# A change to a kernel

A Trainium2 kernel in raw Bass. Each change is traced through the code before it is run; then its result is given, and at the end why.

## The inputs

From the reference program:

~~~python
D_MODEL = 1024
BATCH = 1
SEQ = 512
DEPTH = 1
N_META = 16
D_MIX = 2 * D_MODEL
D_SSD = D_MIX // 2
SSD_HEAD_DIM = 64
SSD_HEADS = D_SSD // SSD_HEAD_DIM
SSD_GROUPS = 2
SSD_HEADS_PER_GROUP = SSD_HEADS // SSD_GROUPS
SSD_STATE = 128
SSD_CONV = 4
SSD_CHUNK = 256
D_XBC = D_SSD + 2 * SSD_GROUPS * SSD_STATE
D_S5 = D_MIX - D_SSD
S5_GROUP_WIDTH = 16
S5_GROUPS = D_S5 // S5_GROUP_WIDTH
S5_STATE = 64
D_FF = 4 * D_MODEL
D_IN_PROJ = D_SSD + D_XBC + SSD_HEADS + D_S5
NORM_EPS = 1e-5
DT_MIN = 0.001
DT_MAX = 0.1
_first_inputs = first_inputs
_narrow_inputs = first_inputs
DEPTH_2 = 2
CTX_LEN = 256
GRID_W = 64
CONV_DIM = 512
CONV_K = 31
NA_HEADS = 8
HEAD_DIM = 64
NA_DIM = NA_HEADS * HEAD_DIM
NA_KH_MAX = 8
NA_KW = 16
ROPE_THETA = 10000.0
FFN_DIM = 2816
FFN_CONV_K = 3
N_BRANCH = 2
EPS = 1e-6
GLU_END = 2 * CONV_DIM
QKV_END = GLU_END + 3 * NA_DIM
IN_DIM = QKV_END + N_BRANCH * D_MODEL
_drawn_inputs = setup_inputs
def setup_inputs(seed=0):
    out = dict(first_inputs(seed))
    for name, value in second_inputs(seed + 1).items():
        if name != "x":
            out[name + "_2"] = value
    return out
def setup_inputs(seed=0):
    import zlib
    import numpy as np
    out = dict(_drawn_inputs(seed))
    spreads = {}
    factors = {'lam_re': 6.675,
     'ctx_2': 2.748,
     'norm1_g_2': 8.0,
     'conv_dw_b_2': 8.0,
     'conv_ln_g_2': 8.0,
     'conv_ln_b_2': 8.0,
     'na_rpb_2': 8.0,
     'norm2_g_2': 6.392,
     'ffn_dw_b_2': 6.896,
     'final_norm_g_2': 2.837}
    for name, (base, spread) in spreads.items():
        noise = np.random.default_rng([zlib.crc32(name.encode()), seed]).standard_normal(out[name].shape)
        drawn = base * np.exp(spread * noise) if base else spread * noise
        out[name] = jnp.asarray(drawn.astype(out[name].dtype))
    for name, factor in factors.items():
        out[name] = (out[name] * factor).astype(out[name].dtype)
    return out
~~~

## The kernel

This version passes the check below. Parts that the changes do not touch are left out, as marked.

~~~python
import math
import numpy as np
import concourse.bass as bass
import concourse.mybir as mybir
from concourse.alu_op_type import AluOpType as ALU
F32 = mybir.dt.float32
F32R = mybir.dt.float32r
ACT = mybir.ActivationFunctionType
AX = mybir.AxisListType
P = 128
DM = 1024
NT = DM // P
# ... lines 13 to 21 left out
LB = 8
NB = TM // LB
# ... lines 24 to 31 left out
CHUNKS2 = [(0, 8), (8, 8), (16, 6)]
GW, GH = 64, 8
NEG = -1e30
ROUND = 12582912.0
TWO_PI_HI, TWO_PI_LO = 6.28125, 2 * math.pi - 6.28125
R = 4
CREDIT = 4
# ... lines 39 to 44 stand in the diff
MIX = {2: (4, 0), 3: (5, 1)}
VEC = {}
def vec_layout():
    at = 0
    for name, n in ([("g_mix", 8), ("cw0", 12), ("cw1", 12), ("cw2", 12), ("cw3", 12), ("cb", 12),
                     ("dtb", 1), ("alog", 1), ("dskip", 8), ("g_ssd", 8), ("b_glu", 16), ("g_s5", 8),
                     ("g_mlp", 8), ("g_final", 8), ("gf2", 8), ("c", 16), ("eps5", 1), ("eps6", 1), ("halfpi", 1), ("one", 1)]
# ... lines 52 to 60 left out
class Steps:
    def __init__(self, sem, names, first=0):
        self.sem, self.names, self.n = sem, names, len(names)
        self.first, self.taken = first, 0
    def part(self, passes):
# ... lines 66 to 68 left out
    def credit(self, eng):
        eng.nop().then_inc(self.sem, CREDIT * self.n)
    def past(self, step, i=0, back=0):
        return (i + (self.first + CREDIT - back)) * self.n + self.names.index(step) + 1
def build(nc, A, out):
    base, K = 16640, 1024
    def at(name, shape, offset, dt=F32):
        assert base + offset + int(np.prod(shape[1:])) * 4 <= 229368, name
        return nc.alloc_sbuf_tensor_at(name, shape, dt, offset=base + offset, align_bytes=4)
    def sem(name):
        return nc.alloc_semaphore(name)
    def steps(name, *names):
        s = Steps(sem(name), names)
        every_steps.append(s)
        return s
    every_steps = []
    wraw = at("wraw", [P, R, 8, P], 0)
    whi = at("whi", [P, R, 8, P], 16 * K, F32R)
    wlo = at("wlo", [P, R, 8, P], 32 * K, F32R)
    O_H, O_HC, O_X = 48 * K, 64 * K, 72 * K
    res = at("res", [P, NT, SEQ], O_H)
    resc = at("resc", [P, NT, CTX], O_HC)
# ... lines 91 to 94 left out
    O_HL = O_HH + 16 * K
    hhi = at("hhi", [P, NT, SEQ], O_HH, F32R)
    hlo = at("hlo", [P, NT, SEQ], O_HL, F32R)
    O_C = O_HL + 16 * K
# ... lines 99 to 101 left out
    O_M = O_V + NVEC * 4
    mod = at("mod", [P, 2, 48, 2], O_M)
    cs = at("cs", [P, 8, 2], O_M + 768)
    gm = at("gm", [P, 2, 2, 8, 2], O_M + 832)
    O_KC = O_M + 832 + 256
    kctx = at("kctx", [P, 4, CTX], O_KC)
    vctx = at("vctx", [P, 2, CONV], O_KC + 4 * K)
    SC = O_KC + 8 * K
    ps = nc.alloc_psum_tensor("ps", [P, 8, 512], F32)
# ... lines 111 to 118 left out
    def col(name, k=0):
        return vec[:, bass.ds(VEC[name][0] + k, 1)]
    def colr(name, n, k=0):
        return vec[:, VEC[name][0] + k:VEC[name][0] + k + n]
    landed = [sem(f"w_landed{s}") for s in range(R)]
    hi_done = [sem(f"w_hi{s}") for s in range(R)]
    lo_done = [sem(f"w_lo{s}") for s in range(R)]
    unit_done = [sem(f"unit_done{s}") for s in range(R)]
    acc_free = [sem(f"acc_free{s}") for s in range(R)]
    s_in = sem("inputs_landed")
    s_cst = sem("const_landed")
# ... lines 130 to 135 stand in the diff
        else:
            with eng.Fori(0, n) as i:
                body(i)
    def acc(s, T):
        return ps[:, 2 * s, 0:T] if T <= 512 else ps[:, 2 * s:2 * s + 2, 0:HALF]
    def flat(ap, T):
        return ap if T <= 512 else ap.rearrange("p (a b) -> p a b", a=2)
    def split_hi(act, g, i=0, rb=0):
# ... lines 144 to 150 stand in the diff
        if g >= N_UNITS:
            return
        s, rnd = slot(g, i, rb)
        pool.wait_ge(hi_done[s], rnd + 1)
        pool.tensor_tensor(wlo[:, s], wraw[:, s], whi[:, s].bitcast(F32), ALU.subtract).then_inc(lo_done[s], 1)
    def pool_units(pool, U, n, per=4):
        def body(i):
            for j in range(per):
                split_lo(pool, U + j + R, i, per // R)
        loop(pool, n, body)
    def act_units(act, U, n, per=4):
        def body(i):
            for j in range(per):
                split_hi(act, U + j + R, i, per // R)
# ... lines 165 to 171 stand in the diff
        for kt in range(nk):
            if ready is not None:
                ready(kt)
            first, end = kt == 0, kt == nk - 1
            if dual:
                parts = [(s + R * (kt // 4), 0, T)]
                first, end = kt % 4 == 0, kt % 4 == 3
# ... lines 179 to 183 left out
        last.then_inc(unit_done[s], 1)
    def read_out(g, i=0, rb=0, back=0):
        return slot(g, i, rb)[1] + 2 - back
    def all_freed(eng, U):
        for s in range(R):
            eng.wait_ge(acc_free[s], (U - 1 - s) // R + 2 if U > s else 1)
    NS = SC + 32 * K
# ... lines 191 to 194 left out
    n_sq, n_acc, n_sum, n_root, n_t, n_hi, n_lo, n_fin = (
        steps("norm_square", "sq"), steps("norm_squares_added", "acc"), steps("norm_sum", "sum"),
        steps("norm_root", "root"), steps("norm_scaled", "t"), steps("norm_hi", "hi"),
        steps("norm_lo", "lo"), steps("norm_in_place", "fin"))
    def norm_act(act, n, src, T, eps, ready=None, split=True, shift=None, dst=None):
        for kt in range(NT):
# ... lines 201 to 224 left out
        for kt in range(NT):
# ... lines 226 to 246 left out
        for kt in range(NT):
# ... lines 248 to 268 left out
    uT = at("uT", [P, NT, TM], SC)
    xbc = at("xbc", [P, XBC_TILES, NCH * CHUNK], SC + 4 * NT * TM)
# ... lines 271 to 277 left out
    s_conv = steps("conv", "conv")
    s_cz = sem("conv_pads_zero")
    s_dta, s_dtd = steps("dt_scalar", "exp", "ln"), steps("dt_vector", "absneg", "dt")
    s_xbc = steps("xbc_ready", "x")
    def proj_pe(pe):
# ... lines 283 to 285 left out
        for kt in range(NT):
# ... lines 287 to 290 left out
        loop_u(U_Z, 2, SEQ, N_META)
    def proj_act(act):
        def u_body(i):
            for j in range(4):
                s, rnd = slot(U_U + j, i, 1)
                act.wait_ge(unit_done[s], rnd + 2)
# ... lines 297 to 299 left out
        s, rnd = slot(U_DT)
        act.wait_ge(unit_done[s], rnd + 2)
# ... lines 302 to 309 left out
        def x_body(i):
            for j in range(4):
                m = i * 4 + j
                s, rnd = slot(U_XBC + j, i, 1)
                act.wait_ge(unit_done[s], rnd + 2)
# ... lines 315 to 320 left out
        def z_body(i):
            for j in range(4):
                s, rnd = slot(U_Z + j, i, 1)
                act.wait_ge(unit_done[s], rnd + 2)
                act.activation(zs[:, i * 4 + j], acc(s, SEQ), ACT.Silu).then_inc(acc_free[s], 1)
                split_hi(act, U_Z + j + R, i, 1)
        loop(act, 2, z_body)
    def proj_dve(dve):
# ... lines 329 to 343 left out
        def body(i):
            for j in range(4):
                m = i * 4 + j
                dve.wait_ge(acc_free[(U_XBC + j) % R], read_out(U_XBC + j, i, 1))
                dve.wait_ge(s_xbc.sem, s_xbc.past("x", m, 2))
                o = cac[:, j % 2]
                dve.tensor_scalar(o, cin[:, j % 2, 0:TM], col("cw0", m), col("cb", m), ALU.mult, ALU.add)
                for k in range(1, 4):
                    dve.drain()
                    ins = dve.scalar_tensor_tensor(o, cin[:, j % 2, k:k + TM], col(f"cw{k}", m), o, ALU.mult, ALU.add)
# ... lines 354 to 380 stand in the diff
                g = colr(f"n{k + 1}{l}", 8).unsqueeze(2).to_broadcast([P, 8, 2])
                dve.tensor_scalar(gm[:, l, k], mod[:, l, off:off + 8], 1.0, None, ALU.add)
                dve.drain()
                ins = dve.tensor_tensor(gm[:, l, k], gm[:, l, k], g, ALU.mult)
        ins.then_inc(s_ad, 1)
    Y = at("Y", [P, NT, NCH * CHUNK], O_HC)
    XS = O_X + 12288
    xc = at("xc", [P, XBC_TILES, CHUNK], XS)
    xdt = at("xdt", [P, 16, HEAD], XS + 6144)
    xe = at("xe", [P, 16, HEAD], XS + 10240)
    btok = at("btok", [P, 2, STATE], XS + 14336)
    cbm = at("cbm", [P, 2, CHUNK], XS + 15360)
    st = at("st", [P, 16, HEAD], XS + 16384)
    wd = at("wd", [P, 16, CHUNK], O_H)
    ce = at("ce", [P, 16, CHUNK], O_H + 8 * K)
    eb = at("eb", [P, 16, CHUNK], O_HH)
    d_v = steps("ssd_vector", "xc", "bt", "xdt", "dl", "xe", "wm", "yo", "state")
    d_p = steps("ssd_tensor", "xt", "bt", "bc", "y", "st")
    d_a = steps("ssd_scalar", "e", "w", "dte")
# ... lines 400 to 405 stand in the diff
            for m in range(8):
                last = pe.transpose(ps[:, m // 4, (m % 4) * P:(m % 4 + 1) * P], xc[:, m], ident)
            last.then_inc(d_p.sem, 1)
            for g in range(2):
                pe.transpose(ps[:, 2, g * P:(g + 1) * P], xc[:, 8 + g], ident)
            for k in range(2):
                pe.transpose(ps[:, 2, 256 + 16 * k:272 + 16 * k], ads[:, k], ident[0:16, 0:16])
            for g in range(2):
                last = pe.matmul(ps[:, 3, g * P:(g + 1) * P], xc[:, 8 + g], xc[:, 10 + g], start=True, stop=True)
            last.then_inc(d_p.sem, 1)
            for h in range(16):
                last = pe.matmul(bc[:, h], ident[0:16, h:h + 1].to_broadcast([16, P]), ads[:, 0], start=True, stop=True)
            last.then_inc(d_p.sem, 1)
            pe.wait_ge(d_v.sem, d_v.past("wm", c))
            pe.wait_ge(d_g.sem, d_g.past("ce", c))
            for h in range(16):
                o = ps[64 * (h % 2):64 * (h % 2) + 64, h // 8, (h // 2 % 4) * P:(h // 2 % 4 + 1) * P]
                pe.matmul(o, xdt[:, h], wd[:, h], start=True, stop=False)
                last = pe.matmul(o, st[:, h], ce[:, h], start=False, stop=True)
            last.then_inc(d_p.sem, 1)
            for g in range(2):
                last = pe.matmul(ps[:, 2 + g], btok[:, g], xe[:, 8 * g:8 * g + 8].rearrange("p a b -> p (a b)"),
                                 start=True, stop=True)
            last.then_inc(d_p.sem, 1)
        loop(pe, NCH, body)
    def ssd_act(act):
        def body(c):
            act.wait_ge(d_p.sem, d_p.past("bc", c))
            act.wait_ge(d_v.sem, d_v.past("state", c, 1))
            act.activation(eb[:, :], bc, ACT.Exp).then_inc(d_a.sem, 1)
            act.wait_ge(d_v.sem, d_v.past("dl", c))
            act.activation(wd[:, :], wd[:, :], ACT.Exp).then_inc(d_a.sem, 1)
            act.activation(dte[:, :], dte[:, :], ACT.Exp).then_inc(d_a.sem, 1)
        loop(act, NCH, body)
    def ssd_pool(pool):
        def body(c):
            pool.wait_ge(d_a.sem, d_a.past("e", c))
            pool.wait_ge(d_v.sem, d_v.past("xc", c))
            pool.wait_ge(d_p.sem, d_p.past("y", c, 1))
            for g in range(2):
                h = slice(8 * g, 8 * g + 8)
                ins = pool.tensor_tensor(ce[:, h], eb[:, h], xc[:, 10 + g].unsqueeze(1).to_broadcast([P, 8, CHUNK]), ALU.mult)
# ... lines 448 to 453 stand in the diff
            t = bass.ds(c * CHUNK, CHUNK)
            dve.wait_ge(d_p.sem, d_p.past("y", c, 1))
            dve.wait_ge(d_g.sem, d_g.past("ce", c, 1))
            dve.tensor_copy(ads[:, :], ad[:, :, t])
            dve.tensor_copy(xc[:, :], xbc[:, :, t]).then_inc(d_v.sem, 1)
            dve.drain()
            dve.wait_ge(d_p.sem, d_p.past("bt", c))
# ... lines 461 to 491 left out
        all_freed(dve, U_OUT1)
        dve.tensor_tensor(Y[:, :, CHUNK:], Y[:, :, CHUNK:], zs[:, :], ALU.mult).then_inc(s_yg.sem, 1)
        dve.drain()
    s_yg = steps("ssd_gated", "gated")
# ... lines 496 to 501 left out
    def add_dve(dve, U, n, dst, T, gate=None):
        def body(i):
            for j in range(4):
                s, rnd = slot(U + j, i, 1)
                dve.wait_ge(unit_done[s], rnd + 2)
                m = i * 4 + j
                d = dst[:, m, 0:T]
                if gate is None:
                    ins = dve.tensor_tensor(d, d, ps[:, s, 0:T], ALU.add)
                else:
                    ins = dve.scalar_tensor_tensor(d, ps[:, s, 0:T], gate(m), d, ALU.mult, ALU.add)
                ins.then_inc(acc_free[s], 1)
        loop(dve, n, body)
        dve.drain()
    Z1, Z2, ZB = O_HC, SC + 4 * NT * TM, O_KC
# ... lines 517 to 519 left out
    bat = at("bat", [P, 2, 4, P], Z1 + 30208)
# ... lines 521 to 525 left out
    u2 = at("u2", [P, 8, LB, 16], Z2 + 2112)
    u3 = at("u3", [P, 8, NB], Z2 + 6208)
# ... lines 528 to 533 left out
    ka = at("ka", [16, 8, LB, 16], Z2 + 20320)
    bc5 = at("bc5", [P, 4, NPAIR, 16], Z2 + 24416)
    d5 = at("d5", [16, S5_G], Z2 + 32608)
    dd = at("dd", [16, 8, 16], Z2 + 32864)
    yg = at("yg", [P, SEQ], Z2 + 11488)
    y2 = at("y2", [P, LB, 8, 16], Z2 + 2112)
    assert Z2 + 33376 + base <= 229368
# ... lines 541 to 547 stand in the diff
    LR, LI, LS, X1, X8, TH, NN, RR, CN, SN, MG, M8, DEN, AM, CR, CI, Q1, Q2 = range(18)
    E8 = 18
    def q(k):
        return pm[:, k]
    def tt(dve, o, a, b, op):
        dve.tensor_tensor(o, a, b, op)
        dve.drain()
# ... lines 555 to 571 left out
    def s5_param_dve(dve):
        dve.wait_ge(s_5in, 48)
        s, rnd = slot(U_OUT1 + 7)
        dve.wait_ge(unit_done[s], rnd + 2)
# ... lines 576 to 640 left out
    def s5_dve(dve):
        def body(i):
            pr = bass.ds(i * 4, 4)
            dve.drain()
            dve.wait_ge(f_p.sem, f_p.past("yt", i, 1))
# ... lines 646 to 665 left out
            ins.then_inc(f_v.sem, 1)
            dve.drain()
            dve.wait_ge(f_p.sem, f_p.past("u2", i))
            dve.tensor_copy(u2[0:NB].rearrange("p g k h -> p k g h"),
                                    ps[0:NB, 4:6].rearrange("p a (k g h) -> p (a k) g h", k=4, g=8)).then_inc(f_v.sem, 1)
            dve.wait_ge(f_p.sem, f_p.past("k", i))
            dve.wait_ge(f_d, (i + 1) * 128)
            dve.tensor_tensor(dd[:, :], ident[0:16, 0:16].unsqueeze(1).to_broadcast([16, 8, 16]),
                              d5[:, bass.ds(i * 8, 8)].unsqueeze(2).to_broadcast([16, 8, 16]), ALU.mult)
            dve.tensor_copy(ka[:, :], ps[0:16, 2:4].rearrange("p a (g k h) -> p (a g) k h", g=4, k=8))
            dve.drain()
            dve.tensor_tensor(ka[:, :, 0], ka[:, :, 0], dd[:, :], ALU.add).then_inc(f_v.sem, 1)
# ... lines 678 to 680 left out
            dve.wait_ge(f_p.sem, f_p.past("w", i))
# ... lines 682 to 687 left out
            dve.tensor_tensor(td, wr, ei, ALU.mult).then_inc(f_v.sem, 1)
# ... lines 689 to 700 left out
            dve.drain()
            n = NB - 1
            dve.tensor_tensor(spv[:, 0, :, 1:], ta[:, :, 0:n], tb[:, :, 0:n], ALU.subtract)
            dve.tensor_tensor(spv[:, 1, :, 1:], tc[:, :, 0:n], td[:, :, 0:n], ALU.add).then_inc(f_v.sem, 1)
            dve.drain()
            dve.wait_ge(f_p.sem, f_p.past("y", i))
            dve.tensor_copy(y2[0:NB].rearrange("p k g h -> p g k h"),
# ... lines 708 to 713 stand in the diff
        pe.wait_ge(s_m0, 1)
        all_freed(pe, U_GLU)
        def body(i):
            pe.wait_ge(f_a.sem, f_a.past("us", i))
            pe.wait_ge(f_v.sem, f_v.past("rot", i, 1))
            for k in range(LB):
                kk = LB - 1 - k
                last = pe.transpose(ps[0:NB, 4 + kk // 4, (kk % 4) * P:(kk % 4 + 1) * P], us[:, k::LB], ident)
            last.then_inc(f_p.sem, 1)
            pe.wait_ge(f_v.sem, f_v.past("ba", i))
# ... lines 724 to 727 left out
            last.then_inc(f_p.sem, 1)
            pe.wait_ge(f_v.sem, f_v.past("ka", i, 1))
# ... lines 730 to 734 left out
            last.then_inc(f_p.sem, 1)
            pe.wait_ge(f_v.sem, f_v.past("u2s", i))
            pe.wait_ge(f_v.sem, f_v.past("y2s", i, 1))
            for g in range(8):
                last = pe.transpose(ps[:, 6 + g // 4, (g % 4) * NB:(g % 4 + 1) * NB],
                                    u2[0:NB, g].rearrange("p k h -> p (k h)"), ident[0:NB, 0:NB])
            last.then_inc(f_p.sem, 1)
            pe.wait_ge(f_a.sem, f_a.past("u3", i))
            for p in range(4):
                for r in range(2):
                    for g in range(2):
# ... lines 746 to 751 stand in the diff
                o = ps[0:NB, 6 + p // 2, (p % 2) * 256:(p % 2 + 1) * 256]
                for r in range(2):
                    pe.matmul(o, spv[:, r, p], cab[:, r, p, :, 1:9].rearrange("p g k h -> p g (k h)"), start=r == 0, stop=False)
# ... lines 755 to 765 stand in the diff
        def body(i):
            act.wait_ge(f_p.sem, f_p.past("u2", i, 1))
            act.activation(us[:, :], uT[:, i], ACT.Copy).then_inc(f_a.sem, 1)
            act.wait_ge(f_p.sem, f_p.past("bat", i))
            act.activation(bat[:, :], ps[:, 0:2].rearrange("p r (q m) -> p r q m", q=4), ACT.Copy).then_inc(f_a.sem, 1)
            act.wait_ge(f_p.sem, f_p.past("u3", i))
            act.wait_ge(f_p.sem, f_p.past("y", i, 1))
            act.activation(u3[:, :].rearrange("p (a g) c -> p a (g c)", a=2),
                                   ps[:, 6:8, 0:4 * NB], ACT.Copy).then_inc(f_a.sem, 1)
            act.wait_ge(f_v.sem, f_v.past("ka", i))
            act.wait_ge(f_p.sem, f_p.past("y", i, 1))
            for k in range(LB):
                r0 = 16 * (LB - 1 - k)
                act.dma_start(mt[r0:r0 + 16, :, 16 * k:], ka[:, :, 0:LB - k].rearrange("p g k h -> p g (k h)")).then_inc(f_d, 16)
            act.wait_ge(f_p.sem, f_p.past("yt", i))
            act.wait_ge(f_v.sem, f_v.past("lo", i, 1))
            for b in range(2):
                ins = act.activation(yg[:, :].rearrange("p (c k) -> p k c", k=LB)[:, 4 * b:4 * b + 4],
                                     ps[:, b, 0:4 * NB].rearrange("p (k c) -> p k c", k=4)[:, :, NB0:], ACT.Gelu)
            ins.then_inc(f_a.sem, 1)
            act.drain()
            act.activation(hhi[:, i], yg[:, :], ACT.Copy).then_inc(f_a.sem, 1)
        loop(act, NT, body)
    def s5_ready(pe):
        return lambda kt: pe.wait_ge(f_v.sem, f_v.past("lo", kt))
    sgl = at("sgl", [P, 2, SEQ], SC + 16 * K)
    s5o = at("s5o", [P, NT, SEQ], SC)
    def pairs_pe(pe, U, n, xh, xl, T):
        loop(pe, n, lambda i: [pe_unit(pe, U + j, i, 1, xh, xl, T) for j in range(4)])
    def glu_act(act):
        act.wait_ge(f_v.sem, f_v.past("lo", NT - 1))
        def body(i):
            for j in range(2):
                split_hi(act, U_GLU + 2 * j + R, i, 1)
                s, rnd = slot(U_GLU + 2 * j + 1, i, 1)
                act.wait_ge(unit_done[s], rnd + 2)
                act.wait_ge(acc_free[(U_GLU + 2 * j) % R], read_out(U_GLU + 2 * j, i, 1, 1))
                act.activation(sgl[:, j], ps[:, s, :], ACT.Sigmoid, bias=col("b_glu", i * 2 + j + 8)).then_inc(acc_free[s], 1)
                split_hi(act, U_GLU + 2 * j + 1 + R, i, 1)
        loop(act, 4, body)
    def glu_dve(dve):
        def body(i):
            for j in range(2):
                s, rnd = slot(U_GLU + 2 * j, i, 1)
                dve.wait_ge(unit_done[s], rnd + 2)
                dve.wait_ge(acc_free[(U_GLU + 2 * j + 1) % R], read_out(U_GLU + 2 * j + 1, i, 1))
                ins = dve.scalar_tensor_tensor(s5o[:, i * 2 + j], ps[:, s, :], col("b_glu", i * 2 + j), sgl[:, j], ALU.add, ALU.mult)
                ins.then_inc(acc_free[s], 1)
            dve.drain()
        loop(dve, 4, body)
    rl = at("rl", [P, 2, SEQ], SC)
    m_v, m_h, m_l = steps("mlp_square", "v"), steps("mlp_hi", "hi"), steps("mlp_lo", "lo")
    rv = at("rv", [P, 2, SEQ], SC + 4 * K)
# ... lines 819 to 827 left out
        for kt in range(NT):
            normed("mlp")(pe)(kt)
        loop(pe, 4, chunk)
    def mlp_act(act):
        act.wait_ge(n_hi.sem, n_hi.past("hi", hi_before[NORM["mlp"]] + NT - 1))
        def chunk(c):
            for m in range(8):
                s, rnd = slot(U_FF + m, c, 4)
                act.wait_ge(unit_done[s], rnd + 2)
# ... lines 837 to 845 left out
    def mlp_dve(dve):
        def chunk(c):
# ... lines 848 to 855 left out
            for m in range(8):
                s, rnd = slot(U_FF + 8 + m, c, 4)
                dve.wait_ge(unit_done[s], rnd + 2)
# ... lines 859 to 862 left out
    qT = at("qT", [P, 4, SEQ], SC)
    kT = at("kT", [P, 4, 6 * P], SC + 8 * K)
    vT = at("vT", [P, 6, CONV], SC + 20 * K)
    pex = at("pex", [P, 2, SEQ], O_HH)
    pT = at("pT", [P, 2, SEQ], O_HH + 4 * K)
    osb = at("osb", [P, 4, CONV], SC + 40 * K + 768)
    sm = at("sm", [P, 3, 2], SC + 48 * K + 768)
    biasb = at("biasb", [P, 2, 4, 2 * P], O_HH + 8 * K)
    qst = at("qst", [P, SEQ], O_HL + 8 * K)
    kst = at("kst", [P, 6 * P], O_HL + 10 * K)
    kcs = at("kcs", [P, CTX], O_HL + 13 * K)
    raw = at("raw", [P, 2, SEQ], O_HL + 8 * K)
    rt = at("rt", [P, 2, SEQ], O_HL + 12 * K)
    vraw = at("vraw", [P, 2, SEQ], O_HH + 8 * K)
    ub = at("ub", [P, 4, SEQ + 2 * PADT], SC + 32 * K)
    co = at("co", [P, 4, SEQ], O_HH)
    cn = at("cn", [P, 4, SEQ], SC + 32 * K)
    gs = at("gs", [P, 2, SEQ], O_HH + 8 * K)
    mhi = at("mhi", [P, NT, SEQ], SC, F32R)
    mlo = at("mlo", [P, NT, SEQ], SC + 16 * K, F32R)
    gt = at("gt", [P, 2 * NT, SEQ], SC)
    mv = at("mv", [P, 2, SEQ], SC + 40 * K)
    fa = at("fa", [P, 2, 2, SEQ], SC)
    fs = at("fs", [P, 2, 2, SEQ], SC + 8 * K)
    lsq = at("lsq", [P, 4, SEQ], SC + 40 * K)
    lmu = at("lmu", [P, SEQ], O_HL)
    lrs = at("lrs", [P, SEQ], O_HL + 2 * K)
    s_bias = sem("attn_bias_landed")
    shared = {}
    U_KV = N_B1 + 2 * N_LAYER
    class Pass:
        def __init__(self, key, layer, lat, U):
# ... lines 895 to 900 left out
            def s(name, *names, passes):
                if name not in shared:
                    shared[name] = steps(name, *names)
                return shared[name].part(passes if full or name[:3] in ("qk_", "v_r", "v_t", "v_d") else 0)
# ... lines 905 to 917 left out
            self.f_a, self.f_v, self.f_h = (s("ffn_a", "a", "g", passes=22), s("ffn_v", "h", "lo", passes=22),
# ... lines 919 to 921 left out
        def gain(self, k):
            return lambda kt: gm[:, self.l, k, kt, self.ci:self.ci + 1]
        def modv(self, part):
            return lambda kt: mod[:, self.l, bass.ds(part * 8 + kt, 1), self.ci]
# ... lines 926 to 933 left out
        for kt in range(NT):
# ... lines 935 to 961 left out
    def inproj_act(act, p, glu=True):
        T = p.T
        if glu:
            def gb(i):
                for j in range(2):
                    m = i * 2 + j
                    split_hi(act, p.U + 2 * j + R, i, 1)
                    s, rnd = slot(p.U + 2 * j + 1, i, 1)
                    act.wait_ge(unit_done[s], rnd + 2)
# ... lines 971 to 974 left out
            def qb(i):
                for j in range(4):
                    s, rnd = slot(p.U + 8 + j, i, 1)
                    act.wait_ge(unit_done[s], rnd + 2)
# ... lines 979 to 985 left out
        else:
            for j in range(4):
                s, rnd = slot(p.U + j)
                act.wait_ge(unit_done[s], rnd + 2)
# ... lines 990 to 995 left out
        for j in range(4):
            s, rnd = slot(Uv + j)
            act.wait_ge(unit_done[s], rnd + 2)
# ... lines 999 to 1004 left out
    def inproj_dve(dve, p, glu=True):
        T = p.T
        if glu:
            dve.memset(ub[:, :, 0:PADT], 0.0)
            dve.memset(ub[:, :, PADT + T:2 * PADT + T], 0.0)
            def gb(i):
                for j in range(2):
                    m = i * 2 + j
                    s, rnd = slot(p.U + 2 * j, i, 1)
                    dve.wait_ge(unit_done[s], rnd + 2)
# ... lines 1015 to 1018 left out
        if p.lat:
            for part, dst in ((0, qT), (1, kT)):
                def qb(j2, part=part, dst=dst):
                    for jj in range(2):
                        j = j2 * 2 + jj
                        m = part * 4 + j
# ... lines 1025 to 1028 left out
                        if part == 0:
# ... lines 1030 to 1063 left out
    def conv_dve(dve, p):
# ... lines 1065 to 1068 left out
        def tap(k):
            for m in range(4):
                o = co[:, m, 0:T]
                dve.scalar_tensor_tensor(o, ub[:, m, bass.ds(k + 1, T)], col(f"dw{l}", k * 4 + 4 + m), o, ALU.mult, ALU.add)
# ... lines 1073 to 1081 left out
        ins = dve.tensor_tensor(cn_(p), co[:, :, 0:T], ps[:, 7, 0:T].unsqueeze(1).to_broadcast([P, 4, T]), ALU.subtract)
# ... lines 1083 to 1120 left out
    def attn_pe(pe, p):
        nj, W, nb = attn(p)
        n = 2 * nj
        all_freed(pe, p.U + 20)
        def body(hp):
# ... lines 1126 to 1144 left out
            def values(u):
# ... lines 1146 to 1148 left out
                for b in range(nb):
                    c = bass.ds(hp * P + 64 * h, 64)
# ... lines 1151 to 1172 left out
    def attn_act(act, p):
# ... lines 1174 to 1176 left out
        def body(hp):
            if p.lat:
                act.wait_ge(p.a_max.sem, p.a_max.past("max", hp * n, 1))
                act.dma_start(biasb[:, :], A["attn_bias"][p.l, hp]).then_inc(s_bias, 16)
            def exps(u):
                act.wait_ge(p.a_max.sem, p.a_max.past("max", hp * n + u))
                act.wait_ge(p.a_out.sem, p.a_out.past("out", hp * n + u, 2))
                act.activation(pex[:, u % 2, 0:W], ps[:, 4 + u % 2, 0:W], ACT.Exp, bias=sm[:, 0, u % 2:u % 2 + 1],
                               accum_out=sm[:, 1, u % 2:u % 2 + 1]).then_inc(p.a_exp.sem, 1)
            exps(0)
            for u in range(n):
                if u + 1 < n:
                    exps(u + 1)
                act.wait_ge(p.a_turn.sem, p.a_turn.past("turned", hp * n + u))
                act.wait_ge(p.a_pv.sem, p.a_pv.past("values", hp * n + u, 2))
                act.activation(pT[:, u % 2, 0:W], ps[:, 6 + u % 2, 0:W], ACT.Copy).then_inc(p.a_pt.sem, 1)
# ... lines 1193 to 1198 left out
    def attn_dve(dve, p):
        nj, W, nb = attn(p)
        n = 2 * nj
        def body(hp):
# ... lines 1203 to 1218 left out
            def outp(u):
# ... lines 1220 to 1224 left out
                dve.tensor_scalar(osb[:, j, bass.ds(hp * P + 64 * h, 64)], ps[:, u % 2, 0:64],
# ... lines 1226 to 1244 left out
    def gates_act(act, p):
        def body(i):
            for j in range(4):
                s, rnd = slot(p.U + 20 + j, i, 1)
                act.wait_ge(unit_done[s], rnd + 2)
                act.activation(gt[:, i * 4 + j, 0:p.T], ps[:, s, 0:p.T], ACT.Sigmoid).then_inc(acc_free[s], 1)
                split_hi(act, p.U + 20 + j + R, i, 1)
# ... lines 1252 to 1256 left out
        def body(i):
            for j in range(4):
                m = i * 4 + j
                split_hi(act, p.U + 36 + j + R, i, 1)
                act.wait_ge(p.m_v.sem, p.m_v.past("v", m))
                act.activation(mhi[:, m, 0:p.T], mv[:, j % 2, 0:p.T], ACT.Copy).then_inc(p.m_h.sem, 1)
        loop(act, 2, body)
    def merge_dve(dve, p):
        T = p.T
        all_freed(dve, p.U + 36)
        def body(i):
            for j in range(4):
                m = i * 4 + j
                s, rnd = slot(p.U + 36 + j, i, 1)
                dve.wait_ge(unit_done[s], rnd + 2)
                gc, ga = gt[:, m, 0:T], gt[:, m + NT, 0:T]
                dve.tensor_tensor(gc, ps[:, s, 0:T], gc, ALU.mult)
                dve.tensor_tensor(ga, ps[:, s + R, 0:T], ga, ALU.mult).then_inc(acc_free[s], 1)
                dve.drain()
                v = mv[:, j % 2, 0:T]
                dve.tensor_tensor(v, gc, ga, ALU.add).then_inc(p.m_v.sem, 1)
                dve.wait_ge(p.m_h.sem, p.m_h.past("hi", m))
                dve.tensor_tensor(mlo[:, m, 0:T], v, mhi[:, m, 0:T].bitcast(F32), ALU.subtract).then_inc(p.m_v.sem, 1)
        loop(dve, 2, body)
    def ffn_units(p):
        U = p.U + 52
# ... lines 1283 to 1285 left out
    def ffn_pe(pe, p):
        n1 = p.norm(1)
        for kt in range(NT):
            pe.wait_ge(n_lo.sem, n_lo.past("lo", hi_before[n1] + kt))
        for U, D, t0, n in ffn_units(p):
            loop(pe, n // 2, lambda i: [pe_unit(pe, U + j, i, 1, xhi, xlo, p.T) for j in range(4)])
            for kt in range(n):
                pe.wait_ge(p.f_v.sem, p.f_v.past("lo", t0 + kt))
            loop(pe, 2, lambda i: [pe_unit(pe, D + j, i, 1, hhi, hlo, p.T, n) for j in range(4)])
    def ffn_act(act, p):
        T, l = p.T, p.l
        for U, D, t0, n in ffn_units(p):
            def body(i):
                for j in range(2):
                    t = i * 2 + (t0 + j)
                    for k, name in enumerate("ag"):
                        s, rnd = slot(U + 2 * j + k, i, 1)
                        act.wait_ge(unit_done[s], rnd + 2)
                        act.wait_ge(p.f_v.sem, p.f_v.past("h", t, 2))
                        act.activation(fa[:, j, k, 0:T], ps[:, s, 0:T], ACT.Identity,
                                                 scale=col(f"fw1{l}", t + 22 * k), bias=col(f"fb{l}", t + 22 * k)).then_inc(p.f_a.sem, 1)
                        split_hi(act, U + 2 * j + k + R, i, 1)
                    act.wait_ge(acc_free[(U + 2 * j + 1) % R], read_out(U + 2 * j + 1, i, 1))
                    act.activation(fs[:, j, 0, 0:T], fa[:, j, 1, 0:T], ACT.Silu).then_inc(p.f_h.sem, 1)
                    act.wait_ge(p.f_v.sem, p.f_v.past("h", t))
                    act.activation(hhi[:, i * 2 + j, 0:T], fs[:, j, 1, 0:T], ACT.Copy).then_inc(p.f_h.sem, 1)
            loop(act, n // 2, body)
            act_units(act, D, 2)
    def ffn_dve(dve, p, last=False):
        T, l = p.T, p.l
        for U, D, t0, n in ffn_units(p):
            def body(i):
                for j in range(2):
                    t = i * 2 + (t0 + j)
                    for k, name in enumerate("ag"):
                        s = slot(U + 2 * j + k)[0]
                        dve.wait_ge(p.f_a.sem, p.f_a.past(name, t))
                        o = fa[:, j, k]
                        dve.scalar_tensor_tensor(o[:, 1:T], ps[:, s, 0:T - 1], col(f"fw0{l}", t + 22 * k), o[:, 1:T], ALU.mult, ALU.add)
                        dve.drain()
                        ins = dve.scalar_tensor_tensor(o[:, 0:T - 1], ps[:, s, 1:T], col(f"fw2{l}", t + 22 * k), o[:, 0:T - 1], ALU.mult, ALU.add)
                        ins.then_inc(acc_free[s], 1)
                    dve.wait_ge(p.f_h.sem, p.f_h.past("silu", t))
                    dve.tensor_tensor(fs[:, j, 1, 0:T], fs[:, j, 0, 0:T], fa[:, j, 0, 0:T], ALU.mult).then_inc(p.f_v.sem, 1)
                    dve.wait_ge(p.f_h.sem, p.f_h.past("hi", t))
                    h = i * 2 + j
                    dve.tensor_tensor(hlo[:, h, 0:T], fs[:, j, 1, 0:T], hhi[:, h, 0:T].bitcast(F32), ALU.subtract).then_inc(p.f_v.sem, 1)
            loop(dve, n // 2, body)
            add_dve(dve, D, 2, p.res, T, gate=p.modv(5))
    passes = [Pass("c0", 0, False, N_B1), Pass("l0", 0, True, N_B1 + N_LAYER),
              Pass("c1", 1, False, U_KV), Pass("l1", 1, True, U_KV + 8)]
    assert N_UNITS == U_KV + 8 + N_LAYER
    added = {"c0b": N_B1 + 44, "c1a": N_B1 + N_LAYER - 8, "l0b": N_B1 + N_LAYER + 44,
# ... lines 1339 to 1361 left out
    with nc.Block() as setup:
        @setup.gpsimd
        def _(pool):
            for s in every_steps:
                s.credit(pool)
            for s in range(R):
                pool.nop().then_inc(unit_done[s], 1)
                pool.nop().then_inc(acc_free[s], 1)
            pool.nop().then_inc(f_d, 128)
    with nc.Block() as block:
        @block.sync
        def _(sp):
            sp.dma_start(xin[:, :], A["x0T"]).then_inc(s_in, 16)
# ... lines 1375 to 1383 stand in the diff
                for j in range(n - n % R, n):
# ... lines 1385 to 1399 stand in the diff
            segment(U_KV + 8, N_B1 + N_LAYER, N_LAYER)
            sp.wait_ge(n_fin.sem, n_fin.past("fin", 2 * NT - 1))
            sp.dma_start(out, res[:, :]).then_inc(s_out, 16)
            sp.wait_ge(s_out, 16)
        @block.tensor
        def _(pe):
# ... lines 1406 to 1412 stand in the diff
            add_pe(pe, U_OUT1, 2, hhi, hlo, SEQ, ready=normed("ssd")(pe))
            s5_pe(pe)
            for kt in range(NT):
                pe.wait_ge(f_v.sem, f_v.past("lo", kt))
            pairs_pe(pe, U_GLU, 4, hhi, hlo, SEQ)
            norm_pe(pe, NORM["s5"], SEQ)
            add_pe(pe, U_OUT2, 2, xhi, xlo, SEQ, ready=normed("s5")(pe))
            norm_pe(pe, NORM["mlp"], SEQ)
            mlp_pe(pe)
            norm_pe(pe, NORM["final1"], SEQ)
            for p in passes:
                full = p.key != "c1"
                norm_all("pe", p, 0)(pe)
# ... lines 1426 to 1436 left out
        def _(act):
            act.wait_ge(s_cst, 32)
            act.activation(cs[:, :], colr("c", 16).rearrange("p (k c) -> p k c", c=2), ACT.Silu).then_inc(s_cs, 1)
# ... lines 1440 to 1447 left out
            act.dma_start(res[:, :], A["x0T"][:, :, N_META:]).then_inc(s_x, 16)
            norm_act(act, NORM["ssd"], ysrc, SEQ, "eps5", ready=lambda e, kt: e.wait_ge(s_yg.sem, s_yg.past("gated")), dst=(hhi, hlo))
            act.wait_ge(n_lo.sem, n_lo.past("lo", 2 * NT - 1))
            act.dma_start(pm[:, 0:3], A["s5_lam"]).then_inc(s_5in, 16)
            act.dma_start(bc5[:, :], A["s5_bc"]).then_inc(s_5in, 16)
            act.dma_start(d5[:, :], A["s5_d"]).then_inc(s_5in, 16)
            act_units(act, U_OUT1, 2)
# ... lines 1455 to 1457 left out
            norm_act(act, NORM["s5"], lambda kt: s5o[:, kt], SEQ, "eps5", ready=lambda e, kt: e.wait_ge(acc_free[(U_GLU + 2 * kt) % R], read_out(U_GLU + 2 * kt)))
# ... lines 1459 to 1461 left out
            norm_act(act, NORM["final1"], rsrc, SEQ, "eps5", ready=lambda e, kt: e.wait_ge(acc_free[(N_B1 - 8 + kt) % R], read_out(N_B1 - 8 + kt)), split=False)
            act.dma_start(resc[:, :], A["ctxT"]).then_inc(s_c, 16)
# ... lines 1464 to 1473 left out
                    norm_all("act", p, 1)(act)
                    ffn_act(act, p)
            norm_act(act, NORM["final2"], rsrc, SEQ, "eps6", ready=lambda e, kt: e.wait_ge(acc_free[(N_UNITS - 8 + kt) % R], read_out(N_UNITS - 8 + kt)), split=False)
        @block.vector
        def _(dve):
            dve.wait_ge(s_cst, 32)
# ... lines 1480 to 1492 stand in the diff
            norm_dve(dve, NORM["mlp"], rsrc, SEQ, g1("g_mlp"))
            mlp_dve(dve)
            norm_dve(dve, NORM["final1"], rsrc, SEQ, g1("g_final"), split=False)
            dve.drain()
            for p in passes:
                full = p.key != "c1"
# ... lines 1499 to 1507 left out
            norm_dve(dve, NORM["final2"], rsrc, SEQ, g1("gf2"), split=False)
        @block.gpsimd
        def _(pool):
            for g in range(R):
                split_lo(pool, g)
            pool_units(pool, U_U, 2)
# ... lines 1514 to 1520 stand in the diff
    c[:, CONST["ident"]:][:, :P] = np.eye(P)
    c[:, CONST["ones"]:][:, :P] = 1 / DM
    c[:, CONST["ones512"]:][:, :P] = 1 / CONV
    c[:, CONST["tri"]:][:, :P] = i[:, None] <= i[None, :]
    r = np.zeros((P, P))
    for m in range(P):
# ... lines 1527 to 1543 left out
def unit_stream(a):
# ... lines 1545 to 1553 left out
    for part in (w[:, o_dt + 16:], dt, w[:, DM:o_dt], w[:, :DM]):
        for u in tiles(part):
# ... lines 1556 to 1570 left out
    assert len(units) == N_B1
# ... lines 1572 to 1643 left out
def arrays_of(a):
# ... lines 1645 to 1651 left out
    out = {
        "x0T": fm(h0), "ctxT": fm(a["ctx_2"][0]), "vecs": packed_vectors(a), "consts": consts(),
        "stream": unit_stream(a), "w_ada": np.concatenate([tiles(a["w_ada_2"][l]) for l in range(2)]),
# ... lines 1655 to 1657 left out
def kernel(**inputs):
# ... lines 1659 to 1662 left out
    A = {k: nc.dram_tensor(k, v.shape, F32, kind="ExternalInput").ap() for k, v in arrays.items()}
    out = nc.dram_tensor("outT", (P, NT, SEQ), F32, kind="ExternalOutput").ap()
    build(nc, A, out)
# ... lines 1666 to 1668 left out
~~~

## The check

Each version is built for the chip and then run in the instruction-level simulator with its race detector on. The run must end, and the outputs must be finite and agree with the reference within bounds. A version can fail by a data race, a semaphore race, a deadlock, NaN or inf, wrong values, a read of memory that it has not written, or a refusal by the build. The simulator fills memory that was never written with NaN and refuses most reads of bytes that still belong to an earlier tile. The race detector takes semaphore waits and drains, with what follows from them, as order. Queue order serves between TensorE's matmuls and transposes, except in the row-tile case below; on another engine it does not order a compute instruction's write after an earlier compute instruction's read, whatever the distance. It also counts as data races, when nothing orders them, two engines on one PSUM bank and 32-partition quadrant, reads included; two matmuls from different row tiles of one tiling mode into one bank and quadrant; and two Pool instructions in which different Q7 cores both read or both write the same 16 partitions, the cores being counted from each operand's start partition. A wait on an engine's compute instruction covers its earlier compute instructions. Most reads of SBUF or PSUM bytes last written under another tensor's name are refused, padding included.

## Change 1, to the kernel above

~~~diff
--- before.py
+++ after.py
@@ -39,6 +39,8 @@
 U_U, U_DT, U_XBC, U_Z = 0, 8, 9, 21
 U_OUT1, U_GLU, U_OUT2, U_FF = 29, 37, 53, 61
 N_B1 = U_FF + 4 * 16
+N_ADA = 2 * 48
+U_ADA = U_GLU + R
 N_LAYER = 20 + 24 + 8 + 16 + 8 + 16 + 8 + 12 + 8
 N_UNITS = N_B1 + 3 * N_LAYER + 8
 WIN_AT = [0, 1, 3, 4]
@@ -130,6 +132,8 @@
     s_out = sem("out_landed")
     def slot(g, i=0, rb=0):
         return g % R, g // R + i * rb
+    def raw_round(g, i=0, rb=0):
+        return slot(g, i, rb)[1] + (N_ADA // R if g >= U_ADA else 0)
     def loop(eng, n, body):
         if n == 1:
             body(0)
@@ -144,7 +148,7 @@
         if g >= N_UNITS:
             return
         s, rnd = slot(g, i, rb)
-        act.wait_ge(landed[s], (rnd + 1) * 16)
+        act.wait_ge(landed[s], (raw_round(g, i, rb) + 1) * 16)
         act.wait_ge(unit_done[s], rnd + 1)
         act.activation(whi[:, s], wraw[:, s], ACT.Copy).then_inc(hi_done[s], 1)
     def split_lo(pool, g, i=0, rb=0):
@@ -165,7 +169,7 @@
         loop(act, min(n, (N_UNITS - R - U) // per), body)
     def pe_unit(pe, g, i, rb, xh, xl, T, nk=8, ready=None, dual=False, wide=False, c0=0):
         s, rnd = slot(g, i, rb)
-        pe.wait_ge(lo_done[s], rnd + 1)
+        pe.wait_ge(lo_done[s], raw_round(g if g < U_GLU else g + R, i, rb) + (1 if g < U_GLU else 0))
         pe.wait_ge(acc_free[s], rnd + 1)
         parts = [(s, 0, T)] if not wide else [(2 * s, 0, T)] if T <= 512 else [(2 * s, 0, HALF), (2 * s + 1, HALF, TM)]
         last = None
@@ -354,27 +358,19 @@
                 ins.then_inc(s_conv.sem, 1)
                 dve.drain()
         loop(dve, 3, body)
-    AW = SC + 16 * K
-    s_al = [sem(f"ada_landed{s}") for s in range(4)]
-    s_ap, s_ad, s_cs = steps("ada_products", "m"), sem("ada_done"), sem("silu_c")
-    araw = at("araw", [P, 4, 8, P], O_HC)
-    def ada_pe(pe):
-        pe.wait_ge(s_cs, 1)
-        all_freed(pe, U_OUT1)
-        def body(i):
-            for s in range(4):
-                pe.wait_ge(s_al[s], (i + 1) * 16)
-                o = ps[:, 7, bass.ds((i * 4 + s) * 2, 2)]
-                for kt in range(8):
-                    last = pe.matmul(o, araw[:, s, kt], cs[:, kt], start=kt == 0, stop=kt == 7)
-                last.then_inc(s_ap.sem, 1)
-        loop(pe, 24, body)
+    s_ad, s_cs = sem("ada_done"), sem("silu_c")
+    def ada_pe(pe, i, part):
+        for j in range(R):
+            g = U_ADA + 4 * part + j
+            s, rnd = slot(g, i, 3)
+            pe.wait_ge(landed[s], (rnd + 1) * 16)
+            for kt in range(8):
+                last = pe.matmul(ps[:, 3, 8 * part + 2 * j:8 * part + 2 * j + 2], wraw[:, s, kt], cs[:, kt], start=kt == 0, stop=kt == 7)
+            last.then_inc(lo_done[s], 1)
     def ada_dve(dve):
-        dve.wait_ge(s_ap.sem, s_ap.past("m", 95))
-        v = ps[:, 7, 0:192].rearrange("p (l m c) -> p l m c", l=2, c=2)
         for l in range(2):
             b = colr(f"bada{l}", 48).unsqueeze(2).to_broadcast([P, 48, 2])
-            dve.tensor_tensor(mod[:, l], v[:, l], b, ALU.add)
+            dve.tensor_tensor(mod[:, l], mod[:, l], b, ALU.add)
         dve.drain()
         for l in range(2):
             for k, off in ((0, 8), (1, 32)):
@@ -400,6 +396,7 @@
     d_g = steps("ssd_gpsimd", "ce")
     bc = ps[:, 4:8].rearrange("p a (h l) -> p (a h) l", h=4)
     def ssd_pe(pe):
+        all_freed(pe, U_OUT1)
         def body(c):
             pe.wait_ge(d_v.sem, d_v.past("xc", c))
             pe.wait_ge(d_v.sem, d_v.past("state", c, 1))
@@ -448,6 +445,8 @@
             ins.then_inc(d_g.sem, 1)
         loop(pool, NCH, body)
     def ssd_dve(dve):
+        s, rnd = slot(U_Z + 7)
+        dve.wait_ge(unit_done[s], rnd + 2)
         dve.memset(st[:, :], 0.0)
         dve.wait_ge(s_xbc.sem, s_xbc.past("x", XBC_TILES - 1))
         def body(c):
@@ -541,7 +540,7 @@
     s_5in = sem("s5_inputs")
     e_pa, e_pv = steps("s5_param_scalar", "step", "mag", "sin"), steps("s5_param_vector", "ls", "angle", "done")
     f_v = steps("s5_vector", "ba", "u2s", "ka", "rot", "sp", "y2s", "lo")
-    f_p = steps("s5_tensor", "u2", "bat", "k", "u3", "w", "y", "yt")
+    f_p = steps("s5_tensor", "u2", "bat", "k", "u3", "w", "y", "yt", "ada")
     f_a = steps("s5_scalar", "us", "bat", "u3", "g", "hi")
     f_d = sem("s5_kernel_moved")
     s_m0 = sem("s5_zeroed")
@@ -708,6 +707,8 @@
                                     ps[0:NB, 6:8].rearrange("p a (g k h) -> p (a g) k h", g=4, k=8)).then_inc(f_v.sem, 1)
             dve.wait_ge(f_a.sem, f_a.past("hi", i))
             dve.tensor_tensor(hlo[:, i], yg[:, :], hhi[:, i].bitcast(F32), ALU.subtract).then_inc(f_v.sem, 1)
+            dve.wait_ge(f_p.sem, f_p.past("ada", i))
+            dve.tensor_copy(mod[:, :].rearrange("p l m c -> p (l m c)")[:, bass.ds(i * 24, 24)], ps[:, 3, 0:24])
             dve.drain()
         loop(dve, NT, body)
     def s5_pe(pe):
@@ -746,6 +747,8 @@
                         last = pe.matmul(ps[64 * g:64 * g + 64, 4 + r, p * NB:(p + 1) * NB],
                                          bat[:, r, p, 64 * g:64 * g + 64], u3[:, 2 * p + g], start=True, stop=True)
             last.then_inc(f_p.sem, 1)
+            pe.wait_ge(f_v.sem, f_v.past("ka", i))
+            ada_pe(pe, i, 0)
             pe.wait_ge(f_v.sem, f_v.past("sp", i))
             pe.wait_ge(f_d, (i + 2) * 128)
             for p in range(4):
@@ -755,11 +758,14 @@
                 for g in range(2):
                     last = pe.matmul(o[:, g * P:(g + 1) * P], u3[:, 2 * p + g], mt[:, 2 * p + g], start=False, stop=g == 1)
             last.then_inc(f_p.sem, 1)
+            ada_pe(pe, i, 1)
             pe.wait_ge(f_v.sem, f_v.past("y2s", i))
             for k in range(LB):
                 last = pe.transpose(ps[:, k // 4, (k % 4) * NB:(k % 4 + 1) * NB],
                                     y2[0:NB, k].rearrange("p g h -> p (g h)"), ident[0:NB, 0:NB])
             last.then_inc(f_p.sem, 1)
+            ada_pe(pe, i, 2)
+            pe.nop().then_inc(f_p.sem, 1)
         loop(pe, NT, body)
     def s5_act(act):
         act.wait_ge(s_m0, 1)
@@ -1375,9 +1381,9 @@
             sp.dma_start(vec[:, :], A["vecs"]).then_inc(s_cst, 16)
             sp.dma_start(cst[:, :], A["consts"]).then_inc(s_cst, 16)
             def load(g, row, i=0, rb=0):
-                s, rnd = slot(g, i, rb)
+                s = g % R
                 if g >= R:
-                    sp.wait_ge(lo_done[s], rnd)
+                    sp.wait_ge(lo_done[s], raw_round(g, i, rb))
                 sp.dma_start(wraw[:, s], A["stream"][row]).then_inc(landed[s], 16)
             def segment(g, row, n):
                 loop(sp, n // R, lambda i: [load(g + j, i * R + (row + j), i, 1) for j in range(R)])
@@ -1385,15 +1391,14 @@
                     load(g + j, row + j)
             for g in range(R):
                 load(g, g)
-            segment(R, R, U_OUT1)
-            s, rnd = slot(U_Z + 7)
-            sp.wait_ge(unit_done[s], rnd + 2)
+            segment(R, R, U_ADA - R)
             def ada(i):
-                for s in range(4):
-                    sp.wait_ge(s_ap.sem, s_ap.past("m", i * 4 + s, 4))
-                    sp.dma_start(araw[:, s], A["w_ada"][i * 4 + s]).then_inc(s_al[s], 16)
-            loop(sp, 24, ada)
-            segment(U_OUT1 + R, U_OUT1 + R, N_B1 - U_OUT1 - R)
+                for j in range(R):
+                    s, rnd = slot(U_ADA + j, i, 1)
+                    sp.wait_ge(lo_done[s], rnd)
+                    sp.dma_start(wraw[:, s], A["w_ada"][i * R + j]).then_inc(landed[s], 16)
+            loop(sp, N_ADA // R, ada)
+            segment(U_ADA, U_ADA, N_B1 - U_ADA)
             segment(N_B1, N_B1, N_LAYER)
             segment(N_B1 + N_LAYER, N_B1, N_LAYER)
             segment(U_KV, N_B1 + N_LAYER + 12, 8)
@@ -1406,7 +1411,6 @@
             pe.wait_ge(s_cst, 32)
             norm_pe(pe, NORM["mix"], TM)
             proj_pe(pe)
-            ada_pe(pe)
             ssd_pe(pe)
             norm_pe(pe, NORM["ssd"], SEQ)
             pe.wait_ge(d_v.sem, d_v.past("state", NCH - 1))
@@ -1480,13 +1484,13 @@
             dve.wait_ge(s_in, 16)
             norm_dve(dve, NORM["mix"], lambda kt: xin[:, kt], TM, g1("g_mix"))
             proj_dve(dve)
-            ada_dve(dve)
             ssd_dve(dve)
             norm_dve(dve, NORM["ssd"], ysrc, SEQ, g1("g_ssd"), dst=(hhi, hlo))
             dve.wait_ge(s_x, 16)
             add_dve(dve, U_OUT1, 2, res, SEQ)
             s5_param_dve(dve)
             s5_dve(dve)
+            ada_dve(dve)
             glu_dve(dve)
             norm_dve(dve, NORM["s5"], lambda kt: s5o[:, kt], SEQ, g1("g_s5"))
             add_dve(dve, U_OUT2, 2, res, SEQ)
@@ -1514,7 +1518,8 @@
             split_lo(pool, U_DT + R)
             pool_units(pool, U_XBC, 5)
             ssd_pool(pool)
-            pool_units(pool, U_OUT1, (N_UNITS - R - U_OUT1) // R)
+            pool_units(pool, U_OUT1, 2)
+            pool_units(pool, U_GLU, (N_UNITS - R - U_GLU) // R)
 def consts():
     c = np.zeros((P, NCONST), np.float32)
     i = np.arange(P)
~~~

### Trace

1. The diff in order.
   - Constants: N_ADA = 96, U_ADA = 37 + 4 = 41.
   - `raw_round` adds 24 rounds for units from 41 on. `split_hi` uses it on `landed`, `pe_unit` on `lo_done`.
   - The old `ada_pe` goes, with `araw`, `s_al`, `s_ap`, bank 7 and the `s_cs` wait. The new one matmuls from `wraw` into bank 3, columns 0..23, and increments `lo_done`.
   - `ada_dve` adds the bias in place on `mod`.
   - `ssd_pe` gains `all_freed`; `ssd_dve` gains a wait on unit 28.
   - `f_p` gains "ada". `s5_dve` copies bank 3 to `mod`; `s5_pe` calls `ada_pe` three times per trip and adds a nop.
   - SP loads the ada tiles through `wraw`; the pool loops are split; `ada_dve` moves after `s5_dve`.

2. Ring counts, slot 1. Units 1, 5, ..., 37 are rounds 0..9, so `landed[1]` reaches 160 and `lo_done[1]` reaches 10 from Pool. SP's first ada load uses `slot(41, 0, 1)` = (1, 10) and waits for 10, which is unit 37 split. PE trip 0, part 0 waits `landed[1]` >= 176 (the 11th load) and increments `lo_done` to 11; SP's next waits 11. A middle trip, i = 4, part 1, has rnd = 10 + 1 + 12 = 23 and waits 384, the 24th load. The last, i = 7, part 2, has rnd 33 and waits 544, the 34th load. Then `load(41)` waits 34 and `split_hi(41)` waits 35 * 16. Slot 0 is the same one round later (unit 40 is round 10). The counts agree.

3. Can `lo_done`, now raised by both Pool and PE, be met by the wrong increments? Pool's increment for unit 41 needs its load, which waits for 34, after all 24 PE increments. The first PE increment needs a load that waits for Pool's tenth. The two sets are strictly sequenced. `pe_unit(37)` waits `raw_round(41)` = 34; with i = 1 it waits 35, unit 41 split. Units below 37 wait rnd + 1, as before. No loop with a base below U_ADA crosses it in a raw wait: `act_units(U_OUT1, 2)` reaches exactly 40, and `pool_units(U_GLU, ...)` starts at 41.

4. Does the ring deadlock? Units 37..40 are split while ACT and Pool run the U_OUT1 loops, before GLU. PE's part 0 then needs only SP loads, and SP needs only PE and Pool. Its added wait is "ka" of the same trip. DVE reaches ka after "k" and `f_d`, both before part 0, and the w step that DVE needs next is already issued. DVE's "ada" wait comes last, after "hi" and "lo", and PE part 2 needs no later DVE step. No cycle appears.

5. Is `cs` still ordered for PE without `s_cs`? ACT writes it at its start; PE waits `f_a` "us", a much later ACT instruction, which covers it. In the ssd hunk, unit 28 has slot 0, rnd 7, so the wait is 9 = one credit + eight units; DVE writes into the projection's operand space only after PE finishes. PE's `all_freed` now guards the ssd banks. Closed on the printed lines.

6. Step numbering. `f_p` has 8 names, credit 32, and 8 increments per trip: seven on matmuls or transposes and one on the nop, so `past("ada", 0)` = 4*8 + 8 = 40. The count is right. `mod` is flat 2*48*2 = 192 = 8 trips of 24; trip i, part p, slot order j is tile 12i + 4p + j, matching `A["w_ada"][i * R + j]`. Values line up.

7. Does the nop's increment mean that part 2's matmuls have landed? Parts 0 and 1 are covered by "yt", raised by a transpose behind them. Part 2 rests on `pe.nop().then_inc(f_p.sem, 1)`. The Trainium skill's PSUM page says a nop is a sequencer instruction whose increment may fire while the matmul is in flight. If the check models that, DVE may read bank 3 while PE writes it. The stated check rule, that a wait on an engine's compute instruction covers its earlier compute instructions, does not plainly excuse it. This remains open.

8. Bank 3 inside a trip. "k" fills banks 2 and 3, and DVE reads `ps[0:16, 2:4]` for ka; part 0 waits "ka" of this trip, which covers that read. Other reads in s5: ACT takes banks 0:2 and 6:8, DVE 4:6 and 6:8. None is bank 3.

9. Bank 3 between trips. The `mod` copy of trip i follows "lo" and increments nothing. Does the next "k" write of bank 3 wait for it? PE waits `f_v.past("ba", i)` in trip i + 1 first, and "ba" is a DVE instruction after the copy. Trips 0..6 close.

10. Bank 3 after trip 7. No "ba" follows. PE then runs `for kt in range(NT): pe.wait_ge(f_v.sem, f_v.past("lo", kt))` and `pairs_pe(pe, U_GLU, 4, ...)`. The last "lo" increment sits on the `hlo` subtraction, one instruction before `dve.wait_ge(f_p.sem, f_p.past("ada", i))` and the copy from `ps[:, 3, 0:24]`; so it does not cover the copy.

11. Do the unit waits cover it? Unit 39 has slot 3, rnd 9, and accumulates in bank 3, as `glu_dve` reads `ps[:, s, :]`. It waits `lo_done[3]` >= 34: ten Pool and twenty-four PE increments, none from DVE. It waits `acc_free[3]` >= 10: one credit and nine units 3..35, the last freed in out1's `add_dve`, before s5. Units 37 and 38 in front use banks 1 and 2 and bring only the same kinds of wait. `ready` is not passed. `glu_dve` comes after the copy but PE need not wait for it before unit 39. So nothing orders DVE's last read of bank 3 before PE's overwrite with `start`, over the same columns and quadrants.

12. Weighing. The trip-7 copy against unit 39 is unordered on the printed lines whatever the timing, and it shares bank and quadrants, so the detector should report it even if the copy usually runs first. The nop is a second, less certain fault of the same kind, met earlier if it counts. The ring counts and tile indices hold. The forecast is a data race on PSUM bank 3 at the hand-over from S5 to GLU.

Verdict before the run: it fails with a data race (chance of passing: 8 in 100).

### Result

The version failed with a semaphore race.

~~~text
SemaphoreRace: PE (I-1623) increments semaphore 147:s5_tensor from 39 to 40 and is not ordered after Activation (I-17478)'s wait for it >= 39, which can be met by PE (I-1582) (incremented it to 39) and also by this update: on hardware the wait may pass after either.
~~~

## Trying a fix

The message is about the count, not bank 3. PE's I-1623 raises `s5_tensor` from 39 to 40: it is `pe.nop().then_inc(f_p.sem, 1)` in trip 0, since 4*8 + 7 = 39 is "yt". Activation's I-17478 waits for that 39, which I-1582, the last transpose, gives. The nop's increment can fire without that transpose having completed, so the wait can pass early. It waits for neither the Activation nor the transpose; change 1 added it, and step 7 left it open. The repair needs completion of part 2's last matmul, which already raises `lo_done[0]`: unit 52 has round 13, hence 14 + 3i. Waiting there lets nop and name go. Steps 10 and 11's uncovered trip-7 copy also needs mending; putting it before the "lo" subtraction makes "lo" cover it.

~~~diff
--- before.py
+++ after.py
@@ -541,5 +541,5 @@
     e_pa, e_pv = steps("s5_param_scalar", "step", "mag", "sin"), steps("s5_param_vector", "ls", "angle", "done")
     f_v = steps("s5_vector", "ba", "u2s", "ka", "rot", "sp", "y2s", "lo")
-    f_p = steps("s5_tensor", "u2", "bat", "k", "u3", "w", "y", "yt", "ada")
+    f_p = steps("s5_tensor", "u2", "bat", "k", "u3", "w", "y", "yt")
     f_a = steps("s5_scalar", "us", "bat", "u3", "g", "hi")
     f_d = sem("s5_kernel_moved")
@@ -706,8 +706,9 @@
             dve.tensor_copy(y2[0:NB].rearrange("p k g h -> p g k h"),
                                     ps[0:NB, 6:8].rearrange("p a (g k h) -> p (a g) k h", g=4, k=8)).then_inc(f_v.sem, 1)
+            s, rnd = slot(U_ADA + 3 * R - 1, i, 3)
+            dve.wait_ge(lo_done[s], rnd + 1)
+            dve.tensor_copy(mod[:, :].rearrange("p l m c -> p (l m c)")[:, bass.ds(i * 24, 24)], ps[:, 3, 0:24])
             dve.wait_ge(f_a.sem, f_a.past("hi", i))
             dve.tensor_tensor(hlo[:, i], yg[:, :], hhi[:, i].bitcast(F32), ALU.subtract).then_inc(f_v.sem, 1)
-            dve.wait_ge(f_p.sem, f_p.past("ada", i))
-            dve.tensor_copy(mod[:, :].rearrange("p l m c -> p (l m c)")[:, bass.ds(i * 24, 24)], ps[:, 3, 0:24])
             dve.drain()
         loop(dve, NT, body)
@@ -766,5 +767,4 @@
             last.then_inc(f_p.sem, 1)
             ada_pe(pe, i, 2)
-            pe.nop().then_inc(f_p.sem, 1)
         loop(pe, NT, body)
     def s5_act(act):
~~~

`f_p` returns to seven completion increments. DVE waits for 14 + 3i on `lo_done[0]`, ending at 35; the next increment needs a load that SP issues only after the same count, so it is ordered after the counted ones. Part 2 needs no "lo", so the earlier copy closes no cycle. "lo" of trip 7 now covers the copy before unit 39. The remaining risk is a fault behind this one, in the ring or in left-out lines. Chance of passing: 83 in 100.

The patched version passed the check.

The run confirms that the patched version, which was not run on a chip, no longer raises the reported race. Removing the nop's increment from `f_p` cures it, and the wait on the increment of part 2's last matmul orders the `mod` copy in its place. The reordering also puts trip 7's copy under "lo", but no run tested either hunk alone, and none reported that hand-over fault. It gives up an overlap: the `hlo` subtraction, and so "lo", now comes after part 2 and the copy.

## Why change 1 failed

The deciding rule is on the Trainium skill's PSUM page: a nop runs on the sequencer and waits only for earlier instructions to be dispatched. Before the change, all seven `f_p` increments of a trip sat on matmuls or transposes, and the ada products had a semaphore of their own, `s_ap`.

For the hand-over, a wait on an engine's compute instruction covers that instruction and its earlier compute instructions but no later one, so "lo" could not cover a copy placed behind it.

A chip would be harmed by the nop: ACT could read banks 0 and 1 while TensorE still writes them, which the PSUM page calls a collision with wrong data. DVE could likewise read bank 3 before part 2's matmuls have landed.

The trace in hindsight. The forecast that the version fails was right, but the fault it named is not the one reported, and step 7 is where it turned. It named the nop and the right skill rule, but asked only whether part 2's matmuls had landed for DVE, and left the matter open.

It did not ask who else waits on `f_p`. `act.wait_ge(f_p.sem, f_p.past("yt", i))` needs the count just below the nop's, with only `ada_pe(pe, i, 2)` between the two increments. Step 6's total is right, but a total does not settle which of the last two increments comes first. Step 8 named ACT's read of banks 0:2 but asked only about bank 3.

Step 12 ranked the nop below the hand-over, as a fault "of the same kind" as the data race, while it is a semaphore race that ACT's wait meets first.

The hand-over fault of steps 10 and 11 stands on the printed code: nothing orders trip 7's copy before unit 39. No run reported it, since the check stopped in trip 0. The patched version removes it by placing the copy before the subtraction that raises "lo".

To carry over. When a change puts a semaphore increment on a nop, check every wait on that semaphore for the nop's own count and for the counts just below it, because the nop can count before earlier instructions of its engine complete. An increment that a wait did not count is safe when it is ordered after that wait, or after the increments that the wait counted.
